# A change to a kernel

A Trainium2 kernel in raw Bass. Each change is traced through the code before it is run; then its result is given, and at the end why.

## The inputs

From the reference program:

~~~python
D_MODEL = 1024
BATCH = 1
SEQ = 256
DEPTH = 2
HEAD_DIM = 64
N_SB_HEADS = 8
N_MOBA_HEADS = 8
N_ATT_HEADS = N_SB_HEADS + N_MOBA_HEADS
ATT_W = N_ATT_HEADS * HEAD_DIM
SB_QBLOCK = 128
MOBA_BLOCK = 256
MOBA_TOPK = 3
MOBA_QBLOCK = 32
N_RET_HEADS = 4
RET_DK = D_MODEL // N_RET_HEADS
RET_DV = 2 * RET_DK
RET_QK_W = N_RET_HEADS * RET_DK
RET_V_W = N_RET_HEADS * RET_DV
RET_CHUNK = 128
D_FF = -(-8 * D_MODEL // 768) * 256
ROPE_THETA = 10000.0
NORM_EPS = 1e-6
GN_EPS = 1e-5
NEG = -1e30
N_EVEN = (DEPTH + 1) // 2
N_ODD = DEPTH // 2
CONV_WIDTH = 512
CONV_GROUPS = 8
CONV_K = 3
MLA_HEADS = 8
MLA_Q_LORA = 256
MLA_KV_LORA = 128
MLA_NOPE = 64
MLA_ROPE = 32
MLA_V = 64
MLA_QK = MLA_NOPE + MLA_ROPE
DIL_PATTERNS = ((128, 1), (512, 4), (2048, 16))
DIL_GROUPS = len(DIL_PATTERNS)
DIL_HEADS = 8
DIL_HEAD_DIM = 64
DIL_WIDTH = DIL_HEADS * DIL_HEAD_DIM
N_BRANCH = 3
Q_BLOCK = 128
EPS = 1e-6
SPLIT_POINTS = tuple(int(v) for v in np.cumsum(SPLIT_SIZES)[:-1])
def setup_inputs(seed=0):
    out = dict(first_inputs(seed))
    for name, value in second_inputs(seed + 1).items():
        if name != "x":
            out[name + "_2"] = value
    return out
def setup_inputs(seed=0):
    import zlib
    import numpy as np
    out = dict(_drawn_inputs(seed))
    spreads = {}
    factors = {'norm_g_2': 2.719,
     'b_gate_2': 2.784,
     'conv_b_2': 6.39,
     'q_a_norm_g_2': 8.0,
     'kv_a_norm_g_2': 8.0,
     'mla_q_norm_g_2': 8.0,
     'mla_k_norm_g_2': 8.0,
     'dil_q_norm_g_2': 8.0,
     'dil_k_norm_g_2': 8.0}
    for name, (base, spread) in spreads.items():
        noise = np.random.default_rng([zlib.crc32(name.encode()), seed]).standard_normal(out[name].shape)
        drawn = base * np.exp(spread * noise) if base else spread * noise
        out[name] = jnp.asarray(drawn.astype(out[name].dtype))
    for name, factor in factors.items():
        out[name] = (out[name] * factor).astype(out[name].dtype)
    return out
~~~

## The kernel

This version passes the check below. Parts that the changes do not touch are left out, as marked.

~~~python
from contextlib import ExitStack
import numpy as np
import concourse.bass as bass
from concourse import mybir
D = 1024
T = 256
P = 128
KT = D // P
HD = 64
D_FF = 2816
FT = D_FF // P
EPS = 1e-6
GN_EPS = 1e-5
MASKED = 1e30
LAYERS2 = 2
# ... lines 16 to 23 left out
B_HYB = B_DOWN1 + FT
HYB_BLOCKS = 88 + 12 + 8
# ... lines 26 to 34 left out
G_HYB = G_DOWN1 + 8
HYB_TILES = 88 + 24 + 8
# ... lines 37 to 52 left out
N_COLS = C_HYB + LAYERS2 * LC
H_BZ, H_DQ, H_DV, H_CZ, H_A = 4, 8, 32, 44, 48
H_MERGE = 64
# ... lines 56 to 64 stand in the diff
         "c0", "c1", "c2", "c3", "c4", "c5", "c6", "c7"]
L1_S = len(ATT_S)
# ... lines 67 to 83 left out
DOWN0_DOTS = {b: [57 + n] for n, b in enumerate((0, 1, 2, 4, 6, 8, 10, 12, 14, 16, 18))}
RET_DOTS = [17, 21, 25, 29]
# ... lines 86 to 102 stand in the diff
    def next(self):
        n = self.n
        self.n += 1
        freed = self.base + (n - self.slots + 1 if n >= self.slots else 0)
        return n % self.slots, freed, self.base + n + 1
class Chain:
    def __init__(self, eng, sem):
        self.eng, self.sem, self.n = eng, sem, 0
# ... lines 111 to 114 left out
    def wait(self, n=None):
# ... lines 116 to 122 left out
def build(nc, a, out):
# ... lines 124 to 130 left out
    with ctx:
        def sb(name, shape, dt=fp32, stack=ctx):
            return stack.enter_context(nc.sbuf_tensor(name, shape, dt))
        def sem(name):
            return ctx.enter_context(nc.semaphore(name))
        x = sb("x", [P, KT, T])
        sq = sb("sq", [P, KT, T])
        hb = sb("hb", [P, 24])
        scol = hb[:, 0:8]
        slopes = sb("slopes", [P, 24])
# ... lines 141 to 145 left out
        rstd = sb("rstd", [P, T])
# ... lines 147 to 155 left out
        G = ctx.enter_context(nc.psum_tensor("G", [P, 2, 512], fp32))
        S = ctx.enter_context(nc.psum_tensor("S", [P, 3, 512], fp32))
        Tp = ctx.enter_context(nc.psum_tensor("Tp", [P, 2, 512], fp32))
        O = ctx.enter_context(nc.psum_tensor("O", [P, 512], fp32))
# ... lines 160 to 204 left out
        vm4 = sb("vm4", [P, 4, 2], stack=ret)
        ret.close()
# ... lines 207 to 213 stand in the diff
        dqk = sb("dqk", [P, 24, T], stack=second)
        dv = sb("dv", [P, 2, 1536], stack=second)
        qkT = sb("qkT", [96, 8, 2 * T], stack=second)
        vm = sb("vm", [P, 2, 512], stack=second)
# ... lines 218 to 226 stand in the diff
        hpair = sb("hpair", [P, T], stack=second)
        ua = sb("ua", [P, 2 + T], stack=second)
        at = sb("at", [P, 4, T], stack=second)
# ... lines 230 to 234 left out
        kpe = sb("kpe", [P, 2, 32], stack=over)
        qk = sb("qk", [P, 2, 2, 8 * 96], stack=over)
        over.close()
# ... lines 238 to 243 stand in the diff
        kpT = ua[0:32, 2:2 + T]
        ra = hpair
        gain0 = silc[:, 0:8]
        u_ret = yr[:, 0:10, :].rearrange("p a c -> p (a c)").rearrange("p (k c) -> p k c", c=640)
        u_ffn = ah[:, 12:22, :].rearrange("p a c -> p (a c)").rearrange("p (k c) -> p k c", c=640)
        sqf = sn[:, :, :].rearrange("p a c -> p (a c)")[:, 0:KT * T].rearrange("p (k n) -> p k n", k=KT)
# ... lines 250 to 256 stand in the diff
        th = sb("th", [P, 6, T], stack=mh_stack)
        mg = sb("mg", [P, 2, T], stack=mh_stack)
# ... lines 259 to 265 stand in the diff
        sq2.close()
        w_raw = [sem(f"w_raw{i}") for i in range(4)]
        w_hi, w_lo = sem("w_hi"), sem("w_lo")
        blk_done = sem("blk_done")
        tok_done = sem("tok_done")
        slot_free = [sem(f"slot_free{i}") for i in range(4)]
# ... lines 272 to 276 left out
        t_ready = sem("t_ready")
        hi_ready = sem("hi_ready")
        h_ready = sem("h_ready")
        s_done, s_free = sem("s_done"), sem("s_free")
        t_done, t_free = sem("t_done"), sem("t_free")
# ... lines 282 to 302 left out
        qk_in, qk_sq, qk_ss, qk_rs, qk_ready = (sem(n) for n in ("qk_in", "qk_sq", "qk_ss", "qk_rs", "qk_ready"))
# ... lines 304 to 309 stand in the diff
        y_hi, y_lo = sem("y_hi"), sem("y_lo")
        half_done = sem("half_done")
        m_ready, m_hi, m_lo = sem("m_ready"), sem("m_hi"), sem("m_lo")
# ... lines 313 to 325 left out
        def gslot(g):
            return G[:, g % 2, 0:T]
        def entry_gain(l, k):
            c = C_HYB + LC + L_NORM + k
            return cols[:, c:c + 1] if l else gain0[:, k:k + 1]
# ... lines 331 to 364 left out
        def _(pool):
# ... lines 366 to 370 left out
            pool.wait_ge(t_ready, 33)
            pool.dma_start(bones[:, :], a["bones"]).then_inc(in_hyb, 16)
            pool.dma_start(dist[:, :], a["dist"]).then_inc(in_hyb, 16)
# ... lines 374 to 388 stand in the diff
                t = 0
                for m in range(n_out):
                    if g + m >= 2:
                        pe.wait_ge(slot_free[(g + m - 2) % 4], taken(g + m - 2) + g4)
                    o = gslot(g + m)
                    for k in range(k_of):
                        c = t % 8
                        slot = (b + t // 8) % 4
                        if c == 0:
                            pe.wait_ge(w_lo, b + t // 8 + 1 + 4 * b4)
# ... lines 399 to 406 left out
                        if t % 8 == 0:
                            ins.then_inc(blk_done, 1)
# ... lines 409 to 411 left out
            def run_late(b, g, k_of, early, moving, each_k, b4=0, g4=0):
                ended, told = set(), 0
                for m, ks in ((0, range(early)), (1, range(early)), (0, range(early, k_of)), (1, range(early, k_of))):
                    o = gslot(g + m)
                    if ks[0] == 0:
                        pe.wait_ge(slot_free[(g + m - 2) % 4], taken(g + m - 2) + g4)
                    for k in ks:
                        n, c = (m * k_of + k) // 8, k % 8
                        slot = (b + n) % 4
                        if c == 0:
                            pe.wait_ge(w_lo, b + n + 1 + 4 * b4)
# ... lines 423 to 429 left out
                        if c == 7:
# ... lines 431 to 434 left out
                            if new:
# ... lines 436 to 442 stand in the diff
                    if jj == 0:
                        pe.wait_ge(slot_free[(g + tt - 2) % 4], taken(g + tt - 2) + g4)
                        pe.wait_ge(slot_free[(g + tt) % 4], taken(g + tt - 4) + g4)
                    if tt == 0:
# ... lines 447 to 456 stand in the diff
                        ins = pe.matmul(o, hh, wl, start=False, stop=(k == KT - 1))
                    if tt == 1:
                        ins.then_inc(blk_done, 1)
                    elif jj == 3:
                        ins.then_inc(tok_done, 1)
            def run_two(b, g, base, b4=0, g4=0, src=None, ready=None, second=None):
# ... lines 463 to 465 left out
                for n in range(2 if second is None else 1):
                    pe.wait_ge(slot_free[(g + n - 2) % 4], taken(g + n - 2) + g4)
                pe.wait_ge(w_lo, b + 2 + 4 * b4)
# ... lines 469 to 475 left out
                for n in range(2):
# ... lines 477 to 481 left out
                    ins.then_inc(blk_done, 1)
            def run_unnormed(b, g, n, src):
# ... lines 484 to 505 left out
                for e in (2, 3):
                    to = G[:, (g + e) % 2, 0:U_WIDE]
# ... lines 508 to 559 left out
            def ada_cols(half, vec):
# ... lines 561 to 565 left out
                to = S[:, 2, :] if vec else O
# ... lines 567 to 572 left out
            def use_s():
                slot, freed, _ = s_ring.next()
                if not (isinstance(freed, int) and freed == 0):
                    pe.wait_ge(s_free, freed)
                return slot
            def use_t():
                slot, freed, _ = t_ring.next()
# ... lines 580 to 582 left out
            def pv_head(odd, parts, ready, bank=None):
                to = O if bank is None else bank
                if not odd and bank is None:
                    _, freed, _ = o_ring.next()
# ... lines 587 to 655 left out
            def moba_scores(i0):
                slots = [use_s(), use_s()]
# ... lines 658 to 768 left out
            for l in range(LAYERS2):
                b4, g4 = l * (HYB_BLOCKS // 4), l * (HYB_TILES // 4)
# ... lines 771 to 774 left out
                def use_s():
                    slot, freed, _ = s_ring.next()
                    pe.wait_ge(s_free, freed)
                    return slot
                def use_t():
                    slot, freed, _ = t_ring.next()
# ... lines 781 to 845 left out
                def d_sums(j, alone=False):
                    slot = use_t()
                    pe.wait_ge(d_sq, l * 24 + j + 1)
# ... lines 849 to 853 left out
                for j in range(24):
                    if j == 0:
                        run(B_HYB + H_DQ, G_HYB + H_DQ, 1, 8, of_h, b4=b4, g4=g4,
                            each_k=lambda k: pe.wait_ge(h_ready, 32 + l * 8 + k + 1))
# ... lines 858 to 868 left out
                        mla_projections()
# ... lines 870 to 876 stand in the diff
                        mla_transposes(5 + j)
                def mla_scores(i):
                    slot = use_s()
                    q, kk = qkT[:, i, 0:T], qkT[:, i, T:2 * T]
                    pe.matmul(S[:, slot, P:384], q[:, P:T], kk, start=True, stop=True)
# ... lines 882 to 898 stand in the diff
                def pair_outs(p):
                    _, freed, _ = o_ring.next()
                    pe.wait_ge(o_free, freed)
# ... lines 902 to 923 stand in the diff
                        block1(BESIDE[0][0])
                        for g in range(G_HYB + H_CZ - 4, G_HYB + H_CZ):
                            pe.wait_ge(slot_free[g % 4], taken(g) + g4)
# ... lines 927 to 959 left out
        def _(act):
# ... lines 961 to 987 left out
            def evac_tokens(g, dst, tt, sums=None):
                for half in range(2):
                    n = 2 * half + tt
                    act.activation(dst[:, tt, half * T:half * T + T], G[:, (g + n) % 2, half * T:half * T + T], ACT.Copy,
                                   accum_out=None if sums is None else sums[:, tt, half:half + 1])\
                       .then_inc(slot_free[(g + n) % 4], 1)
# ... lines 994 to 1034 left out
            def moba_exps(i):
                act.wait_ge(s_free, ATT_S.index(f"m{i}") + 1)
                for qt, r in ((0, slice(0, P)), (1, slice(P, 384))):
                    ins = act.activation(pr[:, i % 2, r], pr[:, i % 2, r], ACT.Exp, scale=-1.0,
                                         bias=mn[:, i % 2, qt:qt + 1], accum_out=rs[:, i % 2, qt:qt + 1])
# ... lines 1040 to 1224 left out
            for l in range(LAYERS2):
                b4, g4 = l * (HYB_BLOCKS // 4), l * (HYB_TILES // 4)
# ... lines 1227 to 1237 left out
                def freed(ins, j):
                    ins.then_inc(slot_free[(G_HYB + j) % 4], 1)
# ... lines 1240 to 1279 left out
                def lora_root(n, width):
                    slot = wait_t()
                    act.activation(cr[:, n, :], Tp[:, slot, 0:T], ACT.Ln, bias=EPS, scale=1.0 / width).then_inc(t_free, 1)
                    act.wait_ge(t_free, L1_T + l * HYB_T + t_ring.n)
                    act.activation(cr[:, n, :], cr[:, n, :], ACT.Exp, scale=-0.5).then_inc(c_ready, 1)
                def rotary_key():
                    slot = wait_t()
                    act.activation(kpe[:, :, :], Tp[:, slot, 0:64].rearrange("p (j c) -> p j c", j=2),
                                   ACT.Copy).then_inc(t_free, 1)
                def d_root(j):
# ... lines 1290 to 1292 left out
                    act.activation(at[:, j % 2, :], Tp[:, slot, 0:T], ACT.Ln, bias=EPS, scale=1.0 / HD).then_inc(t_free, 1)
                    act.wait_ge(t_free, L1_T + l * HYB_T + t_ring.n)
                    act.activation(at[:, j % 2, :], at[:, j % 2, :], ACT.Exp, scale=-0.5).then_inc(d_rs, 1)
                def qk_across(hh):
                    slot = wait_t()
# ... lines 1298 to 1306 stand in the diff
                    if j == 1:
                        lora_root(0, 256)
# ... lines 1309 to 1312 left out
                    if j == 6:
                        act.wait_ge(qk_in, l + 1)
                        act.activation(qks[:, :, :, :], qk[:, :, :, :], ACT.Square).then_inc(qk_sq, 1)
                    if j == 9:
                        act.wait_ge(qk_ss, l + 1)
                        chain.link(act.activation(s32[:, :], s32[:, :], ACT.Ln, bias=EPS, scale=1.0 / 96))
# ... lines 1319 to 1331 stand in the diff
                        act.preload_act_table_set("exp_and_others")
# ... lines 1333 to 1337 left out
                def exps(i):
                    s = i % 2
                    if i < 8:
                        act.wait_ge(s_free, s_base + score_uses(i))
                        low = mn2[:, s, :, 0]
                    else:
                        act.wait_ge(mj_ready, l * 8 + (i - 8 + 1))
                        low = mj[:, s, :]
                    for qt, r in enumerate(spans(i)):
                        ins = act.activation(sn[:, s, r], sn[:, s, r], ACT.Exp, scale=-1.0,
                                             bias=low[:, qt:qt + 1], accum_out=rs2[:, s, qt:qt + 1])
                    ins.then_inc(p_ready, 1)
                def y_split(idx, ready, src):
                    act.wait_ge(*ready)
                    act.activation(yh[:, idx, 0:T], src, ACT.Copy).then_inc(y_hi, 1)
                def head_block(j):
                    done(j)
                    t, kind = (j - H_A) // 4, (j - H_A) % 4
                    if j < H_A:
                        act.activation(cz[:, j - H_CZ, :], gslot(G_HYB + j), ACT.Tanh, scale=0.5).then_inc(tanh_ready, 1)
                    elif kind == 0:
                        freed(act.activation(at[:, 0, :], gslot(G_HYB + j), ACT.Copy), j)
                    elif kind == 3:
                        act.activation(at[:, 2, :], gslot(G_HYB + j), ACT.Tanh, scale=0.5).then_inc(tanh_ready, 1)
                    next_hi(j)
                for i in range(18):
# ... lines 1364 to 1371 left out
                    if i >= 1:
                        for j in TAKEN[i]:
                            if j >= H_A and (j - H_A) % 4 == 3:
                                t = (j - H_A) // 4
                                y_split(t, (a_ready, l * 4 + t + 1), at[:, 3, :])
                    if i >= 3 and i % 2:
# ... lines 1378 to 1384 stand in the diff
                    for q in range(9):
                        j = H_MERGE + 9 * mm + q
                        done(j)
                        if q % 3 < 2:
# ... lines 1389 to 1391 left out
                            freed(act.activation(th[:, pair, :], gslot(G_HYB + n), ACT.Tanh, scale=0.5,
                                                 bias=hb[:, col:col + 1]), n)
                        next_hi(j)
# ... lines 1395 to 1401 stand in the diff
                        hi(B_HYB + H_WO + m + 4, b4)
                    if l == 0:
                        entry_tile(1, m, G_HYB + HYB_TILES - 8 + m, g4)
                        if m == 7:
                            hi(B_HYB + H_WO + m + 4, b4)
                assert t_ring.n == HYB_T
        @block.vector
        def _(dve):
            chain = Chain(dve, dve_own)
            def lo(n, r4=0):
                s = n % 4
                dve.wait_ge(w_hi, n + 1 + 4 * r4)
                dve.tensor_tensor(wlo[:, s, :], raw[:, s, :], whi[:, s, :], ALU.subtract).then_inc(w_lo, 1)
# ... lines 1415 to 1427 left out
            def norm(n_rstd, base_t, base_h, gain, shift, then_lo=()):
                dve.wait_ge(rstd_ready, n_rstd)
                for k in range(KT):
                    dve.scalar_tensor_tensor(out=sq[:, k, :], in0=x[:, k, :], scalar=gain(k), in1=rstd[:, :],
                                             op0=ALU.mult, op1=ALU.mult).then_inc(t_ready, 1)
# ... lines 1433 to 1757 left out
            for bb in range(FT):
                if bb in of_down:
                    m = of_down.index(bb)
                    dve.wait_ge(blk_done, B_DOWN1 + bb + 1)
# ... lines 1762 to 1769 left out
            for l in range(LAYERS2):
                b4, g4 = l * (HYB_BLOCKS // 4), l * (HYB_TILES // 4)
# ... lines 1772 to 1775 left out
                def done(j):
                    dve.wait_ge(blk_done, B_HYB + j + 1 + 4 * b4)
                def freed(ins, n):
                    ins.then_inc(slot_free[(G_HYB + n) % 4], 1)
                def wait_s():
                    slot, _, d_ = s_ring.next()
                    dve.wait_ge(s_done, d_)
                    return slot
                dve.tensor_copy(lcol[:, :], cols[:, C_HYB:].rearrange("p (l c) -> p l c", l=LAYERS2)[:, l, :])\
                   .then_inc(lcol_ready, 1)
                dve.wait_ge(lcol_ready, l * 3 + 1)
                dve.tensor_scalar(hb[:, :], lcol[:, L_BGATE:L_BGATE + 24], 0.5, None, ALU.mult).then_inc(lcol_ready, 1)
                dve.tensor_scalar(nq[:, :], lcol[:, L_DQ:L_DQ + 3], -HD ** -0.5, None, ALU.mult).then_inc(lcol_ready, 1)
# ... lines 1789 to 1796 stand in the diff
                        dve.tensor_tensor(h[:, k, T:2 * T], sq[:, k, :], h[:, k, 0:T], ALU.subtract).then_inc(h_ready, 1)
                if l == 0:
                    dve.wait_ge(ra_ready, 1)
                    dve.tensor_tensor(at[:, 3, :], S[:, 1, 0:T], at[:, 3, :], ALU.mult).then_inc(mf_ready, 1)
# ... lines 1801 to 1816 left out
                for k in range(4):
                    n = G_HYB + k
                    dve.wait_ge(slot_free[n % 4], taken(n) + g4)
# ... lines 1820 to 1918 left out
                for j in range(12):
                    if j < 2:
                        d_norm_tile(22 + j)
                    next_lo(H_DV + j)
                    if 3 <= j <= 6:
                        z_gate(j - 3)
                    if l == 0 and j >= 4:
# ... lines 1926 to 1937 stand in the diff
                        for qt, (r, to) in enumerate(PLACES[grp] if i >= 8 else zip(spans(i), spans(i))):
                            ins = dve.tensor_tensor_reduce(out=sn[:, s, to], in0=S[:, slot, r], in1=add[:, r], scale=1.0,
                                                           scalar=3e38, op0=ALU.add, op1=ALU.min,
                                                           accum_out=mn2[:, s, qt, grp:grp + 1])
                        ins.then_inc(s_free, 1)
                    if i >= 8:
                        dve.wait_ge(s_free, L1_S + l * HYB_S + s_ring.n)
                        dve.tensor_reduce(out=mj[:, s, :], in_=mn2[:, s, :, :], op=ALU.min, axis=AX).then_inc(mj_ready, 1)
# ... lines 1946 to 1953 left out
                def y_split(idx, src):
                    y_n[0] += 1
                    dve.wait_ge(y_hi, l * 12 + y_n[0])
                    dve.tensor_tensor(yh[:, idx, T:2 * T], src, yh[:, idx, 0:T], ALU.subtract).then_inc(y_lo, 1)
                def head_block(j):
                    n = G_HYB + j
                    if j < H_A:
                        dve.wait_ge(tanh_ready, l * 12 + (4 + j - H_CZ + 1))
                        freed(dve.scalar_tensor_tensor(out=cz[:, j - H_CZ, :], in0=cz[:, j - H_CZ, :], scalar=1.0,
                                                       in1=gslot(n), op0=ALU.add, op1=ALU.mult), j)
                        next_lo(j)
                        return
                    t, kind = (j - H_A) // 4, (j - H_A) % 4
# ... lines 1967 to 1973 stand in the diff
                                                     ALU.mult, ALU.add))
                        for tap in (1, 2):
                            chain.link(dve.scalar_tensor_tensor(out=at[:, 1, :], in0=ua[:, tap:tap + T], scalar=w[tap],
# ... lines 1977 to 1997 stand in the diff
                    for j in first:
# ... lines 1999 to 2013 left out
                for mm in range(4):
                    for q in range(6):
# ... lines 2016 to 2025 left out
                        dve.wait_ge(slot_free[gate % 4], taken(gate) + g4)
# ... lines 2027 to 2029 left out
                        else:
                            freed(dve.scalar_tensor_tensor(out=th[:, q, :], in0=th[:, q, :], scalar=1.0, in1=gslot(n),
                                                           op0=ALU.add, op1=ALU.mult), n - G_HYB)
                            dve.wait_ge(slot_free[n % 4], taken(n) + g4)
                            ins = dve.tensor_tensor(mg[:, m % 2, :], mg[:, m % 2, :], th[:, q, :], ALU.add)
# ... lines 2035 to 2039 left out
                            next_lo(bb + 2)
# ... lines 2041 to 2048 stand in the diff
                    freed(dve.tensor_tensor(x[:, m, :], gslot(G_HYB + n), x[:, m, :], ALU.add), n)
                    if l == 0:
                        dve.wait_ge(slot_free[(G_HYB + n) % 4], taken(G_HYB + n) + g4)
                        entry_tile(1, m, lambda: lo(B_HYB + H_WO + m + 4, b4))
                    else:
                        next_lo(H_WO + m)
                assert s_ring.n == HYB_S
def tables():
    f = np.float32
    r = np.arange(P)
    qpos = np.concatenate([np.zeros(P, int), np.full(T, P)])
    kpos = np.concatenate([np.arange(P), np.arange(T)])
    dist = (qpos[None, :] + r[:, None]) - kpos[None, :]
    t = {"ident": np.eye(P, dtype=f), "ones": np.ones((P, P), f)}
    t["cmask"] = np.where(dist >= 0, 0, MASKED).astype(f)
    t["usum"] = (r[:, None] >= r[None, :]).astype(f)
# ... lines 2065 to 2076 stand in the diff
        return (np.arange(T, dtype=f)[:, None] * inv[None, :]).astype(f)
    m = angles(64)
    t["mcos"], t["msin"] = (np.tile(g(m).T, (4, 1)).astype(f) for g in (np.cos, np.sin))
    m = angles(256)
    t["rcos"], t["rsin"] = (np.ascontiguousarray(g(m).T).astype(f) for g in (np.cos, np.sin))
    m = angles(32).reshape(2, P, 16)
# ... lines 2083 to 2101 left out
def lay_out(i):
# ... lines 2103 to 2118 left out
    for l in range(LAYERS2):
        w = i["w_in_2"][l]
        at = np.cumsum([0] + [512] * 4 + [256, 128, 32, 512] + [1536] * 3 + [512, 3072])
        a_b, a_c, a_x, a_z, c_q, c_kv, k_pe, b_z, dq, dk, dv, c_z, gate = (w[:, p:q] for p, q in zip(at[:-1], at[1:]))
# ... lines 2123 to 2166 left out
~~~

## The check

Each version is built for the chip and then run in the instruction-level simulator with its race detector on. The run must end, and the outputs must be finite and agree with the reference within bounds. A version can fail by a data race, a semaphore race, a deadlock, NaN or inf, wrong values, a read of memory that it has not written, or a refusal by the build. The simulator fills memory that was never written with NaN and refuses most reads of bytes that still belong to an earlier tile.

## Change 1, to the kernel above

~~~diff
--- before.py
+++ after.py
@@ -56,9 +56,8 @@
 H_WO = 100
 DIL = (1, 4, 16)
 N_BACK = (128, 128, 128)
-ORDER = (1, 0, 2)
 SLOPES = [2.0 ** (-8.0 * (n + 1) / 24) for n in range(24)]
-HYB_S = 4 + 4 + 8 + 24
+HYB_S = 4 + 4 + 8 + 16
 HYB_T = 2 + 1 + 24 + 8 + 8 + 16
 HYB_O = 8
 ATT_S = ["m0", "m1", "m2", "m3", "z0", "z1", "m4", "m5", "z2", "z3", "m6", "m7", "z4", "z5", "z6", "z7",
@@ -86,17 +85,17 @@
 FFN1_DOTS = {_f: [68 + _f] for _f in range(4, 12)}
 U_LOW = 320
 U_WIDE = T + 2
-WEIGHT_TILES = ((256, 768, 384, 896), (0, 512, 128, 640))
-DIST = (slice(0, 512), slice(512, 768), slice(768, 1024))
-PLACES = [((slice(0, T), slice(0, T)), (slice(T, 2 * T), slice(512, 768))),
-          ((slice(0, P), slice(T, 384)), (slice(P, T), slice(768, 896))),
-          ((slice(0, P), slice(384, 512)), (slice(P, T), slice(896, 1024)))]
+WEIGHT_TILES = ((256, 640), (0, 384, 128, 512))
+PLACES = [((slice(0, T), slice(0, T)), (slice(T, 2 * T), slice(384, 640))),
+          ((slice(0, P), slice(T, 384)), (slice(P, T), slice(640, 768)))]
 def spans(i):
-    return (slice(0, 512), slice(512, 1024)) if i >= 8 else (slice(0, P), slice(P, 384))
-def even_odd(ap):
-    return ap.rearrange("p (i two) -> p two i", two=2)
+    return (slice(0, 384), slice(384, 768)) if i >= 8 else (slice(0, P), slice(P, 384))
+def by_four(ap):
+    return ap.rearrange("p (i r) -> p r i", r=4)
+def in_fours(ap):
+    return ap.rearrange("p (r i) -> p r i", r=4)
 def score_uses(i):
-    return 8 + min(i + 1, 8) + 3 * max(0, i - 7)
+    return 8 + min(i + 1, 8) + 2 * max(0, i - 7)
 class Ring:
     def __init__(self, slots, base=0):
         self.slots, self.base, self.n = slots, base, 0
@@ -207,7 +206,7 @@
         first.close()
         second = ExitStack()
         sb("gap_second", [P, 8], stack=second)
-        dist = sb("dist", [P, 1024], stack=second)
+        dist = sb("dist", [P, 768], stack=second)
         bones = sb("bones", [P, P], stack=second)
         lcs = sb("lcs", [P, 2, 2, 16], stack=second)
         rows = sb("rows", [P, LAYERS2, 2, 96], stack=second)
@@ -218,9 +217,10 @@
         bz = sb("bz", [P, 4, T], stack=second)
         cz = sb("cz", [P, 4, T], stack=second)
         sn = sb("sn", [P, 2, 1024], stack=second)
-        bias = sb("bias", [P, 1024], stack=second)
+        bias = sb("bias", [P, 768], stack=second)
         pt2 = sb("pt2", [P, 2, 1024], stack=second)
-        mn2 = sb("mn2", [P, 2, 2, 3], stack=second)
+        mn2 = sb("mn2", [P, 2, 2, 2], stack=second)
+        sb("gap_mn2", [P, 4], stack=second)
         mj = sb("mj", [P, 2, 2], stack=second)
         rs2 = sb("rs2", [P, 2, 2], stack=second)
         rj = sb("rj", [P, 2, 2], stack=second)
@@ -238,6 +238,7 @@
         sb("gap_yh", [P, 16], stack=second)
         yh = sb("yh", [P, 12, 2 * T], f32r, stack=second)
         u = yh[:, 4:12, :]
+        hy = yh[:, 4:8, :].rearrange("p a c -> p (a c)").rearrange("p (k c) -> p k c", c=T)
         s32 = sb("s32", [P, 32], stack=second)
         second.close()
         wuq = sn[:, :, :].rearrange("p a c -> p (a c)")[:, 0:1536].rearrange("p (k n) -> p k n", k=2)
@@ -250,7 +251,7 @@
         wkv = pt2[:, :, :].rearrange("p a c -> p (a c)")[:, 0:1024]
         mh_stack = ExitStack()
         sb("o_gap", [P, 8], stack=mh_stack)
-        for n, t in (("o_dist", [P, 1024]), ("o_bones", [P, P]), ("o_lcs", [P, 2, 2, 16]),
+        for n, t in (("o_dist", [P, 768]), ("o_bones", [P, P]), ("o_lcs", [P, 2, 2, 16]),
                      ("o_rows", [P, LAYERS2, 2, 96])):
             sb(n, t, stack=mh_stack)
         mh = sb("mh", [P, KT, 2 * T], f32r, stack=mh_stack)
@@ -259,7 +260,7 @@
         mh_stack.close()
         sq2 = ExitStack()
         sb("o2_gap", [P, 8], stack=sq2)
-        for n, t in (("o2_dist", [P, 1024]), ("o2_bones", [P, P]), ("o2_lcs", [P, 2, 2, 16]),
+        for n, t in (("o2_dist", [P, 768]), ("o2_bones", [P, P]), ("o2_lcs", [P, 2, 2, 16]),
                      ("o2_rows", [P, LAYERS2, 2, 96]), ("o2_dqk", [P, 24, T]), ("o2_dv", [P, 2, 1536])):
             sb(n, t, stack=sq2)
         qks = sb("qks", [P, 2, 2, 8 * 96], stack=sq2)
@@ -304,6 +305,7 @@
         d_sq, d_rs, d_norm = sem("d_sq"), sem("d_rs"), sem("d_norm")
         mj_ready = sem("mj_ready")
         bias_ready = sem("bias_ready")
+        hy_ready = sem("hy_ready")
         weights_ready = sem("weights_ready")
         tanh_ready = sem("tanh_ready")
         a_ready = sem("a_ready")
@@ -374,15 +376,25 @@
             pool.dma_start(lcs[:, :, :, :], a["lcs"]).then_inc(in_hyb, 16)
             pool.dma_start(rows[:, :, :, :], a["rows"]).then_inc(in_hyb, 16)
             pool.wait_ge(in_hyb, 64)
-            with pool.Fori(0, LAYERS2) as l:
-                for j in range(24):
-                    head, grp = j // 3, ORDER[j % 3]
-                    k = j - 3
-                    pool.wait_ge(s_free, L1_S + l * HYB_S + (score_uses(8 + k // 3) - 2 + k % 3 if j >= 3 else 0))
-                    c = 8 * grp + head
-                    w = DIST[grp].stop - DIST[grp].start
-                    pool.tensor_tensor(bias[:, DIST[grp]], dist[:, DIST[grp]], slopes[:, c:c + 1].broadcast_to([P, w]),
+            for l in range(LAYERS2):
+                pool.wait_ge(blk_done, B_HYB + 8 + l * HYB_BLOCKS)
+                pool.wait_ge(h_ready, 40 + l * 8)
+                for c, o in ((0, 192), (64, 0), (128, T + 192), (192, T)):
+                    ins = pool.tensor_copy(hy[:, :, c:c + 64], h[:, :, o:o + 64])
+                ins.then_inc(hy_ready, 1)
+                for head in range(8):
+                    taken_s = L1_S + l * HYB_S + (score_uses(7 + head) if head else 1)
+                    pool.wait_ge(s_free, taken_s - 1)
+                    pool.tensor_tensor(bias[:, 0:512], dist[:, 0:512], slopes[:, head:head + 1].broadcast_to([P, 512]),
                                        ALU.mult).then_inc(bias_ready, 1)
+                    if head:
+                        pool.wait_ge(s_free, taken_s)
+                    far, near = (t[:, 512:768].rearrange("p (q c i) -> p q c i", q=2, c=2) for t in (bias, dist))
+                    for c in range(2):
+                        n = 8 + 8 * c + head
+                        pool.tensor_tensor(far[:, :, c, :], near[:, :, c, :],
+                                           slopes[:, n:n + 1].unsqueeze(2).broadcast_to([P, 2, 64]),
+                                           ALU.mult).then_inc(bias_ready, 1)
         @block.tensor
         def _(pe):
             def run(b, g, n_out, k_of, moving, b4=0, g4=0, each_k=None, half=None):
@@ -436,7 +448,7 @@
                                 ins.then_inc(blk_done, new)
                 n = 2 * k_of // 8
                 run(b + n, g + 2, 6, k_of, moving, b4=b4, g4=g4)
-            def run_tokens(b, g, j, b4=0, g4=0, by_parity=False):
+            def run_tokens(b, g, j, b4=0, g4=0, crossed=False):
                 for jj, tt in {0: ((0, 0), (0, 1)), 1: ((1, 0), (1, 1)), 2: ((2, 0),), 3: ((3, 0), (2, 1), (3, 1))}[j]:
                     slot = (b + jj) % 4
                     o = G[:, (g + tt) % 2, :]
@@ -447,10 +459,10 @@
                         pe.wait_ge(w_lo, b + jj + 1 + 4 * b4)
                     for kk in range(2):
                         k = 2 * jj + kk
-                        if by_parity:
-                            hh, hl = even_odd(h[:, k, 0:T])[:, tt, :], even_odd(h[:, k, T:2 * T])[:, tt, :]
-                        else:
-                            hh, hl = h[:, k, tt * P:(tt + 1) * P], h[:, k, T + tt * P:T + (tt + 1) * P]
+                        hh, hl = h[:, k, tt * P:(tt + 1) * P], h[:, k, T + tt * P:T + (tt + 1) * P]
+                        if crossed:
+                            hh, hl = (h[:, k, o + 64:o + 192] for o in (0, T)) if tt == 0 else \
+                                (hy[:, k, o:o + P] for o in (0, P))
                         wh, wl = whi[:, slot, kk * 512:(kk + 1) * 512], wlo[:, slot, kk * 512:(kk + 1) * 512]
                         pe.matmul(o, hh, wh, start=(k == 0), stop=False)
                         pe.matmul(o, hl, wh, start=False, stop=False)
@@ -870,7 +882,10 @@
                     if j >= 19:
                         mla_transposes(j - 19)
                 for j in range(12):
-                    run_tokens(B_HYB + H_DV + j // 4 * 4, G_HYB + H_DV + j // 4 * 4, j % 4, b4, g4, by_parity=True)
+                    if j == 8:
+                        pe.wait_ge(hy_ready, l + 1)
+                    run_tokens(B_HYB + H_DV + j // 4 * 4, G_HYB + H_DV + j // 4 * 4, j % 4, b4, g4,
+                               crossed=j >= 8)
                     if j == 0:
                         d_sums(23)
                     if j < 3:
@@ -882,17 +897,23 @@
                     pe.matmul(S[:, slot, 0:P], q[:, 0:P], kk[:, 0:P], start=True, stop=True).then_inc(s_done, 1)
                 def dil_scores(head):
                     p, e = head // 2, head % 2
-                    places = {0: (3 * p + 2 * e, 64 * e), 1: (3 * p + e, 64 - 64 * e), 2: (3 * p + 1 + e, 64 - 64 * e)}
-                    slots = {}
-                    for grp, qt in ((1, 0), (0, 0), (1, 1), (0, 1), (2, 0), (2, 1)):
-                        if qt == 0:
-                            slots[grp] = use_s()
-                        t, o = places[grp]
-                        tile = slice(qt * P, (qt + 1) * P)
-                        ins = pe.matmul(S[:, slots[grp], PLACES[grp][qt][0]], dqk[o:o + 64, t, tile],
-                                        dqk[o:o + 64, 12 + t, tile if grp else slice(0, T)], start=True, stop=True)
+                    far, near = 64 * e, 64 - 64 * e
+                    slots = [use_s(), use_s()]
+                    for qt in range(2):
+                        for a_ in range(2):
+                            q0 = qt * P + 64 * a_
+                            ins = pe.matmul(S[64 * a_:64 * a_ + 64, slots[0], PLACES[0][qt][0]],
+                                            dqk[far:far + 64, 3 * p + 2 * e, q0:q0 + 64],
+                                            dqk[far:far + 64, 12 + 3 * p + 2 * e, 0:T], start=True, stop=True)
                         if qt:
                             ins.then_inc(s_done, 1)
+                        for t, swap in ((3 * p + e, 0), (3 * p + 1 + e, 1)):
+                            for a_ in range(2):
+                                q0, c = qt * P + 64 * a_, qt * P + 64 * (a_ ^ swap)
+                                keys = dqk[near:near + 64, 12 + t, q0:q0 + 64]
+                                ins = pe.matmul(S[64 * a_:64 * a_ + 64, slots[1], c:c + 64],
+                                                dqk[near:near + 64, t, q0:q0 + 64], keys, start=True, stop=True)
+                    ins.then_inc(s_done, 1)
                 def third_group(i):
                     if i > 8:
                         to_keys(sn[:, (i - 1) % 2, :], WEIGHT_TILES[1])
@@ -902,22 +923,22 @@
                     last = 2 * p + 1
                     n = last + 1 if last < 8 else 8 + 2 * (last - 7)
                     pe.wait_ge(t_free, t_base + (HYB_T - 24 + n))
-                    for grp in range(1 if last < 8 else 3):
-                        for kt in range(2):
-                            for e in range(2):
-                                i = 2 * p + e
-                                to = O[64 * e:64 * e + 64, 0:T]
-                                if i < 8:
-                                    to, v = to[:, P * kt:T], vm[:, kt, 64 * i:64 * i + 64]
-                                    w = pt2[:, e, T * kt:T + P * kt]
-                                elif grp == 0:
-                                    v, w = dv[:, kt, 64 * (i - 8):64 * (i - 7)], pt2[:, e, 512 + T * kt:512 + T * (kt + 1)]
-                                else:
-                                    c = T * (grp - 1) + P * kt
-                                    to, v = to[:, P * kt:P * kt + P], dv[:, kt, 512 * grp + 64 * (i - 8):512 * grp + 64 * (i - 7)]
-                                    w = pt2[:, e, c:c + P]
-                                ins = pe.matmul(to, v, w, start=(grp == 0 and kt == 0),
-                                                stop=(grp == (0 if last < 8 else 2) and kt == 1))
+                    for kt in range(2):
+                        for e in range(2):
+                            i = 2 * p + e
+                            to = O[64 * e:64 * e + 64, 0:T]
+                            if i < 8:
+                                to, v = to[:, P * kt:T], vm[:, kt, 64 * i:64 * i + 64]
+                                w = pt2[:, e, T * kt:T + P * kt]
+                            else:
+                                v, w = dv[:, kt, 64 * (i - 8):64 * (i - 7)], pt2[:, e, T + T * kt:T + T * (kt + 1)]
+                            ins = pe.matmul(to, v, w, start=(kt == 0), stop=(last < 8 and kt == 1))
+                    for n in range(4 if last >= 8 else 0):
+                        for e in range(2):
+                            i = 2 * p + e - 8
+                            c = 512 + 512 * (n % 2) + 64 * i
+                            ins = pe.matmul(O[64 * e:64 * e + 64, 64 * n:64 * n + 64], dv[:, n // 2, c:c + 64],
+                                            pt2[:, e, 64 * n:64 * n + 64], start=False, stop=(n == 3))
                     ins.then_inc(o_done, 1)
                 for i in range(17):
                     if i == 0:
@@ -1298,9 +1319,9 @@
                     act.activation(qkT[:, hh, :], Tp[0:96, slot, :], ACT.Copy).then_inc(t_free, 1)
                 for j in range(24):
                     done(H_DQ + j)
-                    dq = even_odd(gslot(G_HYB + H_DQ + j))
-                    act.activation(sq[:, j % 8, :].rearrange("p (two i) -> p two i", two=2), dq, ACT.Square).then_inc(d_sq, 1)
-                    freed(act.activation(dqk[:, j, :].rearrange("p (two i) -> p two i", two=2), dq, ACT.Copy), H_DQ + j)
+                    dq = gslot(G_HYB + H_DQ + j)
+                    act.activation(sq[:, j % 8, :], dq, ACT.Square).then_inc(d_sq, 1)
+                    freed(act.activation(dqk[:, j, :], dq, ACT.Copy), H_DQ + j)
                     next_hi(H_DQ + j)
                     if j >= 1:
                         d_root(j - 1)
@@ -1319,13 +1340,23 @@
                         act.activation(s32[:, :], s32[:, :], ACT.Exp, scale=-0.5).then_inc(qk_rs, 1)
                     if j >= 19:
                         qk_across(j - 19)
+                def values_out(grp, tt):
+                    g = G_HYB + H_DV + 4 * grp
+                    if grp == 0:
+                        evac_tokens(g, dv[:, :, 0:512], tt)
+                        return
+                    for half in range(2):
+                        n, r = 2 * half + tt, slice(64 * half, 64 * half + 64)
+                        kt, c = (tt, 512 + 512 * half) if grp == 1 else (half ^ tt, 1024 - 512 * half)
+                        act.activation(dv[r, kt, c:c + 512], G[r, (g + n) % 2, :], ACT.Copy)\
+                           .then_inc(slot_free[(g + n) % 4], 1)
                 for j in range(12):
                     if j % 4 == 2:
                         act.wait_ge(tok_done, l * 3 + (6 + j // 4 + 1))
-                        evac_tokens(G_HYB + H_DV + j - 2, dv[:, :, (j - 2) * P:(j + 2) * P], 0)
+                        values_out(j // 4, 0)
                     done(H_DV + j)
                     if j % 4 == 3:
-                        evac_tokens(G_HYB + H_DV + j - 3, dv[:, :, (j - 3) * P:(j + 1) * P], 1)
+                        values_out(j // 4, 1)
                     next_hi(H_DV + j)
                     if j == 0:
                         d_root(23)
@@ -1378,7 +1409,7 @@
                         p = (i - 3) // 2
                         y_split(4 + p, (o_free, L1_O + l * 8 + p + 1), hpair[:, :])
                     if 1 <= i <= 16:
-                        for c0, c1 in ((0, 384),) if i <= 8 else ((0, 512), (512, 1024)):
+                        for c0, c1 in ((0, 384),) if i <= 8 else ((0, 256), (256, 768)):
                             slot = wait_t()
                             act.activation(pt2[:, (i - 1) % 2, c0:c1], Tp[:, slot, 0:c1 - c0], ACT.Copy).then_inc(t_free, 1)
                 for mm in range(4):
@@ -1395,7 +1426,8 @@
                         if q in (6, 8):
                             m = 2 * mm + q // 8
                             act.wait_ge(m_ready, l * 8 + m + 1)
-                            act.activation(mh[:, m, 0:T], mg[:, m % 2, :], ACT.Copy, scale=0.5).then_inc(m_hi, 1)
+                            act.activation(by_four(mh[:, m, 0:T]), in_fours(mg[:, m % 2, :]), ACT.Copy,
+                                           scale=0.5).then_inc(m_hi, 1)
                 act.preload_act_table_set(LNEXP)
                 for m in range(8):
                     if l == 0 and m < 7 or l and m < 4:
@@ -1789,8 +1821,9 @@
                 dve.wait_ge(lcol_ready, l * 3 + 3)
                 def norm_tiles(ks):
                     for k in ks:
-                        dve.scalar_tensor_tensor(out=sq[:, k, :], in0=x[:, k, :], scalar=entry_gain(l, k), in1=rstd[:, :],
-                                                 op0=ALU.mult, op1=ALU.mult).then_inc(t_ready, 1)
+                        dve.scalar_tensor_tensor(out=in_fours(sq[:, k, :]), in0=by_four(x[:, k, :]),
+                                                 scalar=entry_gain(l, k), in1=by_four(rstd[:, :]), op0=ALU.mult,
+                                                 op1=ALU.mult).then_inc(t_ready, 1)
                 def norm_low(ks):
                     for k in ks:
                         dve.wait_ge(hi_ready, 32 + l * 8 + k + 1)
@@ -1926,12 +1959,11 @@
                         x_normed(j - 4)
                 def minima(i):
                     s = i % 2
-                    for grp in ORDER if i >= 8 else (0,):
+                    for grp in range(2 if i >= 8 else 1):
                         slot = wait_s()
                         if i >= 8:
-                            j = 3 * (i - 8) + ORDER.index(grp)
-                            dve.wait_ge(bias_ready, l * 24 + j + 1)
-                            add = bias[:, DIST[grp]]
+                            dve.wait_ge(bias_ready, l * 24 + 3 * (i - 8) + (3 if grp else 1))
+                            add = bias[:, 512 * grp:]
                         else:
                             add = cmask[:, :]
                         dve.memset(mark[:, s_ring.n - 1:s_ring.n], 0.0)
@@ -1967,7 +1999,7 @@
                     if kind == 1:
                         done(j)
                         dve.wait_ge(slot_free[(n - 1) % 4], taken(n - 1) + g4)
-                        freed(dve.tensor_tensor(ua[:, 2:2 + T], gslot(n), at[:, 0, :], ALU.mult), j)
+                        freed(dve.tensor_tensor(by_four(ua[:, 2:2 + T]), in_fours(gslot(n)), in_fours(at[:, 0, :]), ALU.mult), j)
                         dve.wait_ge(slot_free[n % 4], taken(n) + g4)
                         w = [lcol[:, L_CONVW + 4 * tap + t:L_CONVW + 4 * tap + t + 1] for tap in range(3)]
                         chain.link(dve.tensor_scalar(at[:, 1, :], ua[:, 0:T], w[0], lcol[:, L_CONVB + t:L_CONVB + t + 1],
@@ -1977,21 +2009,23 @@
                                                                 in1=at[:, 1, :], op0=ALU.mult, op1=ALU.add))
                     if kind == 2:
                         done(j)
-                        freed(dve.tensor_tensor(at[:, 1, :], gslot(n), at[:, 1, :], ALU.mult), j)
+                        freed(dve.tensor_tensor(by_four(at[:, 1, :]), in_fours(gslot(n)), by_four(at[:, 1, :]), ALU.mult), j)
                     if kind == 3:
                         dve.wait_ge(tanh_ready, l * 12 + (8 + t + 1))
                         freed(dve.scalar_tensor_tensor(out=at[:, 2, :], in0=at[:, 2, :], scalar=1.0, in1=gslot(n),
                                                        op0=ALU.add, op1=ALU.mult), j)
                         dve.wait_ge(slot_free[n % 4], taken(n) + g4)
-                        dve.scalar_tensor_tensor(out=at[:, 3, :], in0=at[:, 1, :], scalar=0.5, in1=at[:, 2, :],
-                                                 op0=ALU.mult, op1=ALU.mult).then_inc(a_ready, 1)
+                        dve.scalar_tensor_tensor(out=in_fours(at[:, 3, :]), in0=by_four(at[:, 1, :]), scalar=0.5,
+                                                 in1=in_fours(at[:, 2, :]), op0=ALU.mult,
+                                                 op1=ALU.mult).then_inc(a_ready, 1)
                     next_lo(j)
                 def pair_gate(p):
                     z = bz[:, p, :] if p < 4 else cz[:, p - 4, :]
                     dve.wait_ge(o_done, L1_O + l * 8 + p + 1)
-                    to, o = (hpair[:, :], O[:, 0:T]) if p < 4 else \
-                        (even_odd(hpair[:, :]), O[:, 0:T].rearrange("p (two i) -> p two i", two=2))
-                    dve.scalar_tensor_tensor(out=to, in0=o, scalar=0.5, in1=z if p < 4 else even_odd(z), op0=ALU.mult,
+                    to, o = hpair[:, :], O[:, 0:T]
+                    if p < 4:
+                        to, o, z = in_fours(to), by_four(o), by_four(z)
+                    dve.scalar_tensor_tensor(out=to, in0=o, scalar=0.5, in1=z, op0=ALU.mult,
                                              op1=ALU.mult).then_inc(o_free, 1)
                 for i in range(18):
                     first = TAKEN[i][:1] if len(TAKEN[i]) > 1 else []
@@ -2041,8 +2075,9 @@
                         if q in (3, 5):
                             m = 2 * mm + q // 4
                             dve.wait_ge(m_hi, l * 8 + m + 1)
-                            dve.scalar_tensor_tensor(out=mh[:, m, T:2 * T], in0=mg[:, m % 2, :], scalar=0.5,
-                                                     in1=mh[:, m, 0:T], op0=ALU.mult, op1=ALU.subtract).then_inc(m_lo, 1)
+                            dve.scalar_tensor_tensor(out=by_four(mh[:, m, T:2 * T]), in0=in_fours(mg[:, m % 2, :]),
+                                                     scalar=0.5, in1=by_four(mh[:, m, 0:T]), op0=ALU.mult,
+                                                     op1=ALU.subtract).then_inc(m_lo, 1)
                 for m in range(8):
                     done(H_WO + m)
                     n = HYB_TILES - 8 + m
@@ -2065,12 +2100,19 @@
     q2 = np.concatenate([np.arange(T), np.arange(P, T)])
     k2 = np.concatenate([np.zeros(T, int), np.full(P, P)])
     t["sbm"] = np.where(k2[None, :] + r[:, None] < q2[None, :], 0, -MASKED).astype(f)
-    q = np.arange(T).reshape(P, 2).T
-    far = q[:, :, None] - q.reshape(-1)[None, None, :]
-    near = [np.where((far >= 0) & (far % d == 0) & (far // d <= back), far, MASKED) for d, back in zip(DIL, N_BACK)]
-    t["dist"] = np.concatenate([near[0][0], near[0][1]] + [near[g][n][:, n * P:(n + 1) * P] for g in (1, 2) for n in range(2)],
-                               axis=1).astype(f)
-    t["slopes"] = np.tile(np.array(SLOPES, f)[None, :], (P, 1))
+    q = np.arange(T).reshape(64, 4).T.reshape(2, 2, 64)
+    rows_, own = q.reshape(2, P), np.stack([q, q[:, ::-1]]).reshape(2, 2, P)
+    def near(far, d, back):
+        return np.where((far >= 0) & (far % d == 0) & (far // d <= back), far, MASKED)
+    wide = [near(rows_[e][:, None] - q.reshape(-1)[None, :], DIL[0], N_BACK[0]) for e in range(2)]
+    half = r[:, None] // 64 == r[None, :] // 64
+    both = [np.where(half, near(rows_[e][:, None] - own[0, e][None, :], DIL[1], N_BACK[1]),
+                     near(rows_[e][:, None] - own[1, e][None, :], DIL[2], N_BACK[2])) for e in range(2)]
+    t["dist"] = np.concatenate(wide + both, axis=1).astype(f)
+    steep = np.array(SLOPES, f).reshape(3, 8)
+    low = np.broadcast_to(r[:, None] < 64, (P, 8))
+    t["slopes"] = np.concatenate([np.tile(steep[0], (P, 1)), np.where(low, steep[1], steep[2]),
+                                  np.where(low, steep[2], steep[1])], axis=1).astype(f)
     t["bones"] = np.kron(np.eye(2), np.ones((64, 64))).astype(f)
     def angles(d):
         inv = f(10000.0) ** (-np.arange(0, d, 2, dtype=f) / f(d))
~~~

### Trace

1. The hunks, in order.
- Constants: `ORDER` goes, `HYB_S` 40→32, new `WEIGHT_TILES`, `PLACES` and `spans`, `by_four`/`in_fours` for `even_odd`, `score_uses` with 2 per head.
- SBUF: `dist` and `bias` 1024→768, `mn2` 12→8 floats plus a 4-float gap, the overlay copies of `dist` shrink, `hy` is a view of `yh[:, 4:8, :]`.
- Semaphore `hy_ready`.
- Pool: unrolled layer loop, copies `h`→`hy`, three bias pieces per head.
- PE: `run_tokens(crossed=)`, wait on `hy_ready`, new `dil_scores`, new `pair_outs`.
- ACT: plain `dqk` evacuation, `values_out`, `pt2` copies, permuted `mh`.
- DVE: permuted `sq`, minima over 2 groups, permuted `ua`, `at`, `hpair`, `mh`.
- Tables: `dist`, `slopes`.

2. Token order. `in_fours(sq)` receives `by_four(x)`, so position 64r+i holds token 4i+r. Is the inverse applied everywhere? `by_four(ua)` takes `in_fours(gslot)*in_fours(at0)`, giving natural order for the convolution. Kind 2 keeps `at[:,1]` natural, and kind 3 writes `in_fours(at[:,3])`. MLA pairs take `by_four(O)` and `by_four(bz)` to `in_fours(hpair)`, which fits a natural `bz`; the lines that fill `bz` are left out. `mh` is written as `by_four` from `in_fours(mg)`, and its low half the same way. These close.

3. Scores. For p=0, e=0 the far products use rows 0:64 of `dqk` tile 0 and write `slots[0]`. The near ones use rows 64:128 of tiles 0 and 1 and write `slots[1]`. The Trainium skill's PSUM page makes two row tiles in one bank a collision. Each slot is a 2 KiB bank of `S [P,3,512]`, and each takes only one row tile per use; reuse passes through `use_s`. Each output region has one start/stop matmul, so clearing bits costs nothing. Closed.

4. Near layout. For qt=0, rows a=0 have group 1 in columns 0:64 and group 2 (swap) in 64:128; rows a=1 have group 2 in 0:64 and group 1 in 64:128. `dist` uses `own[0]` where `half` holds and the swapped `own[1]` elsewhere: the same keys. `slopes` column 8+head is group 1 for low rows and group 2 for high; 16+head is the reverse. Both match.

5. Weights. `sn` holds far qt0 at 0:256, near qt0 at 256:384, far qt1 at 384:640, near qt1 at 640:768. `WEIGHT_TILES[0]=(256,640)` goes to `pt2[0:256]`, and (0,384,128,512) goes to `pt2[256:768]`. ACT copies (0,256) and (256,768). `pair_outs` reads `T+T*kt`, i.e. 256:512 and 512:768. Aligned.

6. Values. Near query class n=2 reads `dv[:,1,512+64i:...]`: low rows must be group 1 of class 2, high rows group 2 of class 2. `values_out(1, tt=1)`, half 0 supplies the low rows. Group 2, tt=0 uses h[64:192], whose high rows are class 2: kt = 1^0 = 1, c = 1024-512 = 512. Right. Class 0 comes from tt=1, `hy` columns 64:128 copied from o=0: kt=0, c=512. Classes 1 and 3 land in block 1024. `O` begins with start=True at kt=0 for each e over 0:T, and the four narrow matmuls add. Closed.

7. Counts. Bias increments are 3 per head, 24 per layer; DVE waits 1 and 3 for head 0, 22 and 24 for head 7. `score_uses(8)`=18, so Pool for head 1 waits for 17 before rewriting 0:512 and 18 before the near part. `score_uses(15)`=32=`HYB_S`. Two uses per head times 8, plus 16, is 32. At l=1 head 0 waits L1_S+32, after all readers. Closed.

8. Legality. Pool touches only SBUF: `hy` and `h` slices are [P,8,64], and the slope broadcast is [P,2,64]. ACT half-row copies start at partition 0 or 64 on both sides. Nothing is refused here.

9. Who owns the bytes of `hy`? `yh` is allocated immediately after `over.close()`, preceded only by `gap_yh` of 16 floats. The `over` stack ended with `kpe` (64 floats) and `qk` (2·2·768 = 3072 floats). So `over` shares its base with `gap_yh`. In floats from that base, `yh` is 16..6160, `hy` (slots 4..7, 512 each) is 2064..4112, and `s32` is 6160..6192.

10. Where is `qk`? Let X be what `over` holds before `kpe`; those lines are left out. `qk` is X+64..X+3136. Its end is at least 3136, above the start of `hy` at 2064. To clear `hy` it would have to start at 4112 or later, ending at 7184 or later. `s32` is live between `qk_ss` and `qk_rs` while `qk` awaits normalization, so starting there would put `qk` over live `s32`, unless X exceeds about 6128 floats. With `qk` below `s32`, X ≤ 3024, so `qk` starts at 3088 or lower. It then overlaps `hy` for every such X.

11. Are the lifetimes disjoint? Pool copies after `blk_done >= B_HYB+8` and `h_ready >= 40` at l=0, about the start of the 24 DQ tiles. That closes the reuse of `u`, if its readers are blocks 0..7. `qk` is filled before ACT's `qk_in` wait at j=6, squared there, and used through `mla_transposes(j-19)` and `mla_transposes(5+j)` up to DV j=2. PE first needs `hy` at DV j=8. So `hy` must survive from the copy to DV j=8, with the whole life of `qk` in between.

12. Does any wait order the two? Pool waits on nothing from MLA before the copies (no `qk_in`, no `t_free`). The only printed waiter on `hy_ready` is PE at j==8, after the last `qk` transpose in its queue. So the Pool write to `hy` and the evacuation into `qk` are unordered. If Pool is first, `qk` overwrites `hy`, and the group 2 values of classes 3 and 0 are garbage. If Pool is late, it destroys `qk`. No schedule keeps both.

13. Later reuse of `hy`: `y_split(4+p)` writes after `o_free`, which follows `o_done` from PE and so follows PE's reads. That side closes. The 256- and 512-float shifts of later `second` buffers against earlier overlays rest on lines left out.

14. Weighing. Layout, counts and bank use hold. The fault found is the placement of `hy` in bytes that `qk` occupies between copy and use, with no ordering. A race detector should meet conflicting accesses by Pool and the `qk` writer before outputs are compared. The residual doubt is the unprinted head of `over`. The forecast is a data race in SBUF.

Verdict before the run: it fails with a data race (chance of passing: 25 in 100).

### Result

The version failed with a data race.

~~~text
RaceCondition: Single-core race (core 0)
WRITE(kpe) without proper synchronization with prior op WRITE(yh) which is Pool instruction #89, but this WRITE is only synchronized with Pool instructions through #4.
Prior Instruction I-300 :  PL TensorCopy wait:S[h_ready]>=40 out=[dt.float32r@yh_set+2048:[[6144, 128], [256, 8], [1, 64]]] in=[dt.float32r@h_set+192:[[4096, 128], [512, 8], [1, 64]]] 
Current Instruction I-12520 : ACT Activation wait:S[t_done]>=18 out=[dt.float32@kpe_set:[[64, 128], [1, 64]]] in=[dt.float32@Tp_set+512:[[1024, 128], [1, 64]], 0, 1, 0] func=ActivationFunctionType.Copy  update:S[t_free]++1
~~~

## Trying a fix

Step 12 found it. Pool #89 (I-300), first copy into `hy` at `yh_set+2048`, waits only on `blk_done` and `h_ready`; ACT I-12520 (`rotary_key`) then writes `kpe`, `qk`'s neighbour in `over`, ordered only through Pool #4. The copy must follow PE's last `qk` transpose.

~~~diff
--- before.py
+++ after.py
@@ -378,5 +378,5 @@
             pool.wait_ge(in_hyb, 64)
             for l in range(LAYERS2):
-                pool.wait_ge(blk_done, B_HYB + 8 + l * HYB_BLOCKS)
+                pool.wait_ge(blk_done, B_HYB + H_DV + 4 + l * HYB_BLOCKS)
                 pool.wait_ge(h_ready, 40 + l * 8)
                 for c, o in ((0, 192), (64, 0), (128, T + 192), (192, T)):
~~~

PE makes its last `qk` transposes after DV j=2, and the awaited count comes in j=3, so Pool's copies follow the use of `kpe` and `qk`. PE needs `hy` only at j=8 and nothing before it waits for Pool's new work, so no cycle appears. `h` stays live meanwhile. The risks are a left-out late reader or writer of those bytes, and second faults from the shifted buffers; neither looks strong enough to expect failure. Chance of passing: 77 in 100.

The patched version passed the check.

The run confirms that Pool's copy after the first four value blocks removes the race; it was not run on a chip. This cures the fault: the bytes get a new tenant only after the old one. "The copy must follow" holds only while `hy` shares bytes with `kpe` or `qk`. Count `B_HYB + H_DV + 3`, also first reached in j=3, would do by the printed order, untested. The copies' overlap with the 24 `dqk` tiles is given up.

## Why change 1 failed

The deciding rule, from the message, is that conflicting writes by different engines need a wait chain even under different tensor names. Before the change the printed Pool code wrote nothing into `yh`, and `run_tokens` read its rows straight from `h`, so these bytes had no early Pool write to order.

A chip would be harmed too. The architecture page of the Trainium skill calls unsynchronized access to the same memory a real hazard. With Pool first, `kpe` and then `qk` overwrite values that PE still needs (not run on a chip).

The trace in hindsight. Steps 9 to 12 decided it. One clause in step 12 is false: "No schedule keeps both". A Pool copy that lands after the last `qk` transpose (value loop `j` = 2) and before PE's wait at `j == 8` keeps both, and the patched version forces exactly this.

Step 10 bounded the unprinted head X by assuming that `qk` lies below live `s32`. The message removes the doubt about an overlap: `kpe`, directly before `qk`, meets `hy`, so X lies above 2000. The reported pair is the `kpe` write, where the trace named the `qk` evacuation; the cause is the same. Step 11's "if its readers are blocks 0..7" rested on left-out lines.

To carry over. When a change adds a view into a buffer that reuses a closed stack's bytes, add up float offsets for both stacks and require a wait chain from the old tenant's last use to the new write, or from the new data's last read to the old tenant's write.
